# A change to a kernel

A Trainium2 kernel in raw Bass. Each change is traced through the code before it is run; then its result is given, and at the end why.

## The inputs

From the reference program:

~~~python
D_MODEL = 1024
BATCH = 1
SEQ = 256
DEPTH = 2
NORM_EPS = 1e-6
CONV_WIDTH = 4
DN_HEADS = 4
DN_HEAD_DIM = 128
DN_WIDTH = DN_HEADS * DN_HEAD_DIM
DN_CHUNK = 64
MB_HEADS = 4
MB_HEAD_DIM = 128
MB_WIDTH = MB_HEADS * MB_HEAD_DIM
MB_BLOCK = 256
MB_TOP_K = 3
MB_QUERY_BLOCK = 16
MB_SCALE = MB_HEAD_DIM ** -0.5
ROPE_THETA = 500000.0
ROPE_DIMS = MB_HEAD_DIM // 4
LRU_WIDTH = 512
LRU_GROUPS = 8
LRU_GROUP_DIM = LRU_WIDTH // LRU_GROUPS
LRU_C = 8.0
N_BRANCH = 3
FFN_HIDDEN = -(-8 * D_MODEL // (3 * 256)) * 256
IN_SPLIT_WIDTHS = (DN_WIDTH, DN_WIDTH, DN_WIDTH, DN_WIDTH, DN_HEADS, DN_HEADS,
                   MB_WIDTH, MB_WIDTH, MB_WIDTH, LRU_WIDTH, LRU_WIDTH, N_BRANCH * D_MODEL)
IN_COLS = sum(IN_SPLIT_WIDTHS)
kernel_name = 'hybrid_deltanet_moba_rglru_block'
~~~

The reference program's inputs, by name, type and shape:

~~~text
x: float32 [1, 256, 1024]
norm_mix: float32 [2, 1024]
w_in: float32 [2, 1024, 7688]
b_gate: float32 [2, 3072]
dn_conv: float32 [2, 4, 1536]
dn_a_log: float32 [2, 4]
dn_dt_bias: float32 [2, 4]
dn_norm: float32 [2, 128]
dn_out: float32 [2, 512, 1024]
mb_out: float32 [2, 512, 1024]
lru_conv_w: float32 [2, 4, 512]
lru_conv_b: float32 [2, 512]
lru_w_r: float32 [2, 8, 64, 64]
lru_b_r: float32 [2, 512]
lru_w_i: float32 [2, 8, 64, 64]
lru_b_i: float32 [2, 512]
lru_lambda: float32 [2, 512]
lru_out: float32 [2, 512, 1024]
w_o: float32 [2, 1024, 1024]
norm_ffn: float32 [2, 1024]
ffn_in: float32 [2, 1024, 5632]
ffn_down: float32 [2, 2816, 1024]
norm_final: float32 [1024]
~~~

## The kernel

This version passes the check below. Parts that the changes do not touch are left out, as marked.

~~~python
from contextlib import ExitStack
import numpy as np
import concourse.bass as bass
from concourse import mybir
F32 = mybir.dt.float32
F32R = mybir.dt.float32r
I32 = mybir.dt.int32
ALU = mybir.AluOpType
ACT = mybir.ActivationFunctionType
AX = mybir.AxisListType.X
P = 128
D = 1024
T = 256
L = 2
HEADS = 4
HD = 128
# ... lines 17 to 20 left out
KT = D // P
HALF = 1024
C_IN = 30
# ... lines 24 to 27 left out
CH = C_IN + C_Y + C_WO + C_FFN
NH = 2 * CH
FFN0 = C_IN + C_Y + C_WO
RING = 5
AHEAD = RING - 1
ROOT = -27.0 / 1024
MV0 = 26
CONVS, LX = (2, 3, 0, 1, 4, 5), (12, 13)
AT = {2: 4, 6: 6, 3: 8, 7: 10, 0: 12, 8: 14, 1: 16, 9: 18, 4: 20, 14: 22, 5: 24, 12: 30, 13: 32, 15: 34}
# ... lines 37 to 42 stand in the diff
def _place(names):
    at = 0
    for name, n in names:
        OFF[name] = at
        at += n
    return at
NPAR = _place([("conv", 16 * TAPS), ("convb", 4), ("br", 4), ("bi", 4), ("lam", 4),
               ("dnorm", 1), ("alog", 4), ("dtb", 4), ("wr", 512), ("wi", 512)])
# ... lines 51 to 62 left out
    def up(self, step=None, layer=None):
        self.n += 1
        if step is not None:
            self.mark(step, layer)
        return self.sem, 1
    def mark(self, step, layer=None):
        self.new[self.layer if layer is None else layer, step] = self.n
    def at(self, layer, step):
        return self.sem, self.marks.get((layer, step), 1)
    def last(self, back=0):
        return self.sem, self.n - back
def build(nc, wstream, params, gbias, consts, norms, final, x_in, ident_in, ab_in, mixture, turned, out, known):
    ctx = ExitStack()
    with ctx:
        def sb(name, shape, dt=F32):
            return ctx.enter_context(nc.sbuf_tensor(name, shape, dt))
        def sem(name):
            return ctx.enter_context(nc.semaphore(name))
        raw = sb("raw", [P, RING, HALF])
# ... lines 82 to 89 stand in the diff
        con = sb("con", [P, NCON])
        ident = sb("ident", [P, P])
        par = sb("par", [P, NPAR])
        nrm = sb("nrm", [P, 2 * L * KT])
        tmp = sb("tmp", [P, 2, 2 * T])
        tmq = sb("tmq", [P, 2 * T])
        Tm = sb("Tm", [P, 8, SUB])
        Rm = sb("Rm", [P, 8, SUB])
        Rs = sb("Rs", [P, 4, SUB])
        inv = sb("inv", [P, 8, P])
        attnT = sb("attnT", [P, 8, P])
        Vb = sb("Vb", [P, 8, HD])
        Kend = sb("Kend", [P, HEADS, HD])
        small = sb("small", [P, 308])
        wab = sb("wab", [P, KT, 16], F32R)
        rab = sb("rab", [P, L, KT, 8])
        bank = [ctx.enter_context(nc.psum_tensor(f"bank{i}", [P, 512], F32)) for i in range(8)]
# ... lines 107 to 114 left out
        PE = Signal(sem("tensor_done"), "pe", known)
        DV = Signal(sem("vector_done"), "dv", known)
        AC = Signal(sem("scalar_done"), "ac", known)
# ... lines 118 to 122 left out
        def p_(name, i=0, n=1, p=slice(0, P)):
            return par[p, OFF[name] + i:OFF[name] + i + n]
        sm = {}
        at = 0
# ... lines 127 to 134 left out
        def tiles(t, n, p=slice(0, P)):
            return proj[p, t:t + n, :]
        def flat(ap):
            return ap.rearrange("p a b -> p (a b)")
# ... lines 139 to 146 left out
        ROT, AB, E1, NC, N01, CM, XM = 48, 44, 36, 40, 42, 44, 46
# ... lines 148 to 150 left out
        XC, TR, TI, A0, UU, HS = 12, 8, 0, 24, 20, 12
# ... lines 152 to 174 left out
        CONV_AT = tuple(AT[c] + 2 for c in CONVS)
        NM = L * NH
        def raw_of(m):
            return raw[:, m % RING, :]
        def whi_of(m):
            return whi[:, m % RING, :]
        def wlo_of(m):
            return wlo[:, m % RING, :]
# ... lines 183 to 186 left out
        def gate_tiles(e, t):
            return flat(tiles(TG + 4 * e + 2 * t, 2))
        def mix_tiles(t, hf):
            return flat(tiles(MIX + 4 * t + 2 * hf, 2))
        def mix_turned(hf, i):
# ... lines 192 to 205 stand in the diff
            return flat(tiles(HID + 2 * (j % 2), 2)) if by_transfer(j) else bank[3][:, :]
        def hid_count(l, j):
            return l * (PAIRS - 2) + j
        def xt_of(kt, t):
            return bank[6 + kt // 4][:, (kt % 4) * P:(kt % 4 + 1) * P] if t else bank[kt // 2][:, (kt % 2) * P:(kt % 2 + 1) * P]
# ... lines 211 to 213 left out
        def _(sp):
            def load(m):
                if m >= RING:
                    sp.wait_ge(*DV.at("w", ("lo", m - RING)))
                sp.dma_start(raw_of(m), wstream[m // 2, :, (m % 2) * HALF:(m % 2 + 1) * HALF]).then_inc(loaded_raw[m % RING], 16)
# ... lines 219 to 230 left out
            for l in range(L):
# ... lines 232 to 234 left out
                for k in range(NH):
                    j, r = divmod(k - 2 * FFN0 - 6, 6)
                    if r == 0 and by_transfer(j):
                        for t in range(2):
                            sp.wait_ge(*DV.at(l, ("hid32", j, t)))
                            for a in range(4):
                                sp.dma_start(turned[j % 2, :, :, t * P + 32 * a:t * P + 32 * a + 32].rearrange("b c r -> c b r"),
                                             proj[32 * a:32 * a + 32, TH + 2 * (j % 2) + t, :].rearrange("c (b r) -> c b r", r=32)).then_inc(written_hid, 16)
                    if r == 1 and by_transfer(j):
                        sp.wait_ge(written_hid, 128 * hid_count(l, j))
                        sp.dma_start(proj[:, HID + 2 * (j % 2):HID + 2 * (j % 2) + 2, :],
                                     turned[j % 2].rearrange("(f b) c t -> (b c) f t", f=2)).then_inc(loaded_hid, 16)
                    if k == 70:
                        for t in range(2):
                            sp.wait_ge(*DV.at(l, ("mix32", t)))
                            for a in range(4):
                                sp.dma_start(mixture[:, :, t * P + 32 * a:t * P + 32 * a + 32].rearrange("b c r -> c b r"),
                                             flat(tiles(MIX32 + 2 * t, 2, slice(32 * a, 32 * a + 32))).rearrange("c (b r) -> c b r", r=32)).then_inc(written_mix, 16)
                        sp.wait_ge(written_mix, 128 * (l + 1))
                        sp.dma_start(tiles(MIXT, 4), mixture.rearrange("(f b) c t -> (b c) f t", f=4)).then_inc(loaded_mix, 16)
                    if l * NH + k + RING < NM:
                        load(l * NH + k + RING)
# ... lines 257 to 268 left out
        def _(pe):
            def products(dst, wcol, m, hi, lo, first, last):
                pe.matmul(dst, whi_of(m)[:, wcol], hi, start=first, stop=False, skip_group_check=True)
                pe.matmul(dst, whi_of(m)[:, wcol], lo, start=False, stop=False, skip_group_check=True)
                return pe.matmul(dst, wlo_of(m)[:, wcol], hi, start=False, stop=last, skip_group_check=True)
            def wait_split(l, k):
# ... lines 275 to 286 stand in the diff
                for t in range(2):
                    tok = slice(t * P, (t + 1) * P)
                    for i in range(2):
                        kt, col = (k % 2) * 2 + i, slice(i * 512, (i + 1) * 512)
                        dst, hi, lo = bank[base + t][:, :], bhi[:, 4 * br + kt, tok], blo[:, 4 * br + kt, tok]
                        pe.matmul(dst, hi, whi_of(m)[:, col], start=kt == 0, stop=False, skip_group_check=True)
                        pe.matmul(dst, hi, wlo_of(m)[:, col], start=False, stop=False, skip_group_check=True)
                        ins = pe.matmul(dst, lo, whi_of(m)[:, col], start=False, stop=kt == 3, skip_group_check=True)
                ins.then_inc(*PE.up(("bulk", k)))
            def by_tokens(l, k, hi, lo, first):
                m = l * NH + k
                for t in range(2):
                    tok = slice(t * P, (t + 1) * P)
                    for c in range(2):
                        dst, col = bank[4 + 2 * t + c][:, :], slice(c * 512, (c + 1) * 512)
                        pe.matmul(dst, hi[:, tok], whi_of(m)[:, col], start=first, stop=False, skip_group_check=True)
                        pe.matmul(dst, hi[:, tok], wlo_of(m)[:, col], start=False, stop=False, skip_group_check=True)
                        ins = pe.matmul(dst, lo[:, tok], whi_of(m)[:, col], start=False, stop=False, skip_group_check=True)
                ins.then_inc(*PE.up(("bulk", k)))
            def by_tokens_last(l, k, hi, lo, between):
                for t in range(2):
                    tok = slice(t * P, (t + 1) * P)
                    for h in range(2):
                        m = l * NH + k - 1 + h
                        for c in range(2):
                            dst, col = bank[4 + 2 * t + c][:, :], slice(c * 512, (c + 1) * 512)
# ... lines 313 to 317 left out
                        if t == 1 and h == 0:
                            ins.then_inc(*PE.up(("bulk", k - 1)))
                            between()
                PE.mark(("bulk", k))
            def gate_up_first(l, k, q, between):
                for t in range(2):
                    tok = slice(t * P, (t + 1) * P)
                    for h in range(2):
                        m = l * NH + k - 1 + h
                        for n in range(2):
                            kt, col = 2 * (q - 1 + h) + n, slice(n * 512, (n + 1) * 512)
                            pe.wait_ge(*DV.at(l, ("ffn", "lo", t, kt)))
                            dst = gu_bank(0, t)[:, :]
# ... lines 331 to 335 left out
                        if t == 1 and h == 0:
                            ins.then_inc(*PE.up(("bulk", k - 1)))
                    if q == 3:
                        ins.then_inc(*PE.up(("gu", 0, t)))
                if q < 3:
                    ins.then_inc(*PE.up(("bulk", k)))
                else:
                    PE.mark(("bulk", k))
            def gate_up(l, k, j, q):
                m = l * NH + k
                for t in range(2):
# ... lines 347 to 350 left out
                    for n in range(2):
                        kt, col = 2 * q + n, slice(n * 512, (n + 1) * 512)
                        dst = gu_bank(j, t)[:, :]
# ... lines 354 to 358 left out
                if q < 3:
                    ins.then_inc(*PE.up(("bulk", k)))
# ... lines 361 to 375 left out
            def down_half(l, k, j, q, t):
                m, b, tok = l * NH + k, 2 * (j % 2) + q, slice(t * P, (t + 1) * P)
                for c in range(2):
                    dst, col = bank[4 + 2 * t + c][:, :], slice(c * 512, (c + 1) * 512)
# ... lines 380 to 385 left out
            def last_group(l):
                j = PAIRS - 1
                for t in range(2):
                    i = 2 * j - 2 + t
                    pe.wait_ge(*DV.at(l, ("hid", 1 + (i - 3) // 2, (i - 3) % 2)))
                    for q in range(4):
# ... lines 392 to 396 left out
                        elif t == 1:
                            ins.then_inc(*PE.up(("bulk", LASTK + q)))
# ... lines 399 to 409 left out
                for q in range(2):
                    down_half(l, LASTK + 4 + q, j - 1, q, 1).then_inc(*PE.up(("bulk", LASTK + 4 + q)))
                pe.wait_ge(*DV.at(l, ("hidden", j, 1)))
                down_half(l, LASTK + 6, j, 0, 1).then_inc(*PE.up(("bulk", LASTK + 6)))
# ... lines 414 to 419 left out
            def x_transpose(l, step, t):
                for c in range(2):
# ... lines 422 to 427 left out
                    for kt in range(4 * c, 4 * c + 4):
# ... lines 429 to 431 left out
                        if kt % 2:
                            ins.then_inc(*PE.up((step, "xT", t, kt // 2)))
            def token_half(l, k, q, t, dst):
                m, tok = l * NH + k, slice(t * P, (t + 1) * P)
                for n in range(2):
                    kt, col = 2 * q + n, slice(n * 512, (n + 1) * 512)
                    if k < 4:
                        pe.wait_ge(*DV.at(l, ("mix", "lo", t, kt)))
# ... lines 440 to 443 left out
            def z_in_turns(l):
                for q, t in ((0, 0), (1, 0), (0, 1), (1, 1), (2, 0), (2, 1), (3, 0), (3, 1)):
# ... lines 446 to 450 left out
                    elif t == 1:
                        ins.then_inc(*PE.up(("bulk", q)))
# ... lines 453 to 455 left out
            def z_tokens(l):
                for t in range(2):
                    for q in range(4):
# ... lines 459 to 463 left out
                        elif t == 1:
                            ins.then_inc(*PE.up(("bulk", q)))
                        if t == 0 and q == 2:
                            x_transpose(l, "mix", 1)
                PE.mark(("bulk", 3))
            def mv_tokens(l, k):
# ... lines 470 to 476 left out
                if q < 3:
                    ins.then_inc(*PE.up(("bulk", k)))
                else:
                    PE.mark(("bulk", k))
            def gate_tokens(l, k):
                e, q = divmod(k - GATE0, 4)
                for t in range(2):
                    if q == 0:
                        if e > 1:
                            pe.wait_ge(*DV.at(l, ("gate", e - 2, t)))
# ... lines 487 to 493 stand in the diff
                if q < 3:
                    ins.then_inc(*PE.up(("bulk", k)))
                else:
                    PE.mark(("bulk", k))
            def turn_mixed(l, hf):
                for t in range(2):
                    pe.wait_ge(*DV.at(l, ("mixf", hf, t)))
                    for f in range(4):
                        ins = pe.transpose(mix_turned(hf, f // 2)[:, (f % 2) * T + t * P:(f % 2) * T + (t + 1) * P],
                                           mix_tiles(t, hf)[:, f * P:(f + 1) * P], ident[:, :])
                ins.then_inc(*PE.up(("mixT", hf)))
            def exact(dst, lhsT, rhs, start=True, stop=True):
                return pe.matmul(dst, lhsT, rhs, start=start, stop=stop, skip_group_check=True)
            def turn(b, j, src):
                return pe.transpose(b3(b + j // 4, 4)[:, j % 4, :], src, ident[:, :])
            def side(l, k):
                if k == 3:
                    pe.wait_ge(*DV.at(l, "wab"))
                    for kt in range(KT):
                        pe.matmul(bank[3][0:16, 0:T], wab[:, kt, :], ahi[:, kt, :], start=kt == 0, stop=False, skip_group_check=True)
                        ins = pe.matmul(bank[3][0:8, 0:T], wab[:, kt, 0:8], alo[:, kt, :], start=False, stop=kt == KT - 1, skip_group_check=True)
# ... lines 515 to 650 left out
                if k in (40, 42):
                    w = "wi" if k == 40 else "wr"
                    if k == 40:
                        pe.wait_ge(*DV.at(l, ("xc", 1)))
# ... lines 655 to 674 left out
            for l in range(L):
# ... lines 676 to 678 left out
                for k in range(NH):
                    c, half = divmod(k, 2)
# ... lines 681 to 693 left out
                    if MV0 <= k < MV0 + 4:
                        mv_tokens(l, k)
                        side(l, k)
                    elif GATE0 <= k < 2 * C_IN:
                        gate_tokens(l, k)
# ... lines 699 to 708 stand in the diff
                        if half == 0:
                            if i == 0:
                                pe.wait_ge(*DV.at(l, ("gate", 4, 1)))
                                pe.wait_ge(*DV.at(l, "dn_out"))
                            if i == 1:
# ... lines 714 to 719 left out
                    elif c < FFN0:
                        i = k - 2 * (C_IN + C_Y)
# ... lines 722 to 725 left out
                        if i < KT - 2:
                            by_tokens(l, k, ahi[:, i, :], alo[:, i, :], i == 0)
                        if i == 1:
                            turn_mixed(l, 1)
                        if i == KT - 1:
# ... lines 731 to 749 left out
        def _(act):
            def hi(m):
                act.wait_ge(*landed(m))
                if m >= RING:
                    act.wait_ge(*PE.at((m - RING) // NH, ("bulk", (m - RING) % NH)))
                act.copy(whi_of(m), raw_of(m)).then_inc(*AC.up(("hi", m), "w"))
# ... lines 756 to 758 left out
            def x_round(l, step, nidx, t, kts):
                tok = slice(t * P, (t + 1) * P)
                for kt in kts:
                    if kt % 2 == 0:
                        act.wait_ge(*PE.at(l, (step, "xT", t, kt // 4 * 2 + 1 if t else kt // 2)))
                    act.activation(ahi[:, kt, tok], xt_of(kt, t), ACT.Copy,
                                   scale=nrm[:, nidx * KT + kt:nidx * KT + kt + 1]).then_inc(*AC.up((step, "hi", t, kt // 2)))
            def x_scaled(l, t):
                act.wait_ge(*DV.at(l, ("mix", "nr", t)))
                act.activation(flat(tiles(XS + 4 * t, 2)), x[:, t, 0:512], ACT.Copy, scale=sm["nr"][:, t:t + 1]).then_inc(*AC.up(("xs", t)))
# ... lines 769 to 786 left out
            def mix_norm(l):
# ... lines 788 to 790 left out
                hi(l * NH + 1)
                x_scaled(l, 0)
                hi(l * NH + 2)
                x_round(l, "mix", 2 * l, 0, range(KT))
# ... lines 795 to 797 left out
                hi(l * NH + 3)
                x_scaled(l, 1)
                x_round(l, "mix", 2 * l, 1, range(KT))
            def ffn_norm(l):
                for t in range(2):
                    x_round(l, "ffn", 2 * l + 1, t, range(KT))
                for t in range(2):
                    squares("ffn", t)
            def wab_hi(l):
                if l == 0:
                    act.wait_ge(loaded_ab, 16)
                act.copy(wab[:, :, 0:8], rab[:, l, :, :]).then_inc(*AC.up("wabh"))
            def squares(step, t):
# ... lines 811 to 832 stand in the diff
                    wab_hi(l)
                if k == 3:
                    act.wait_ge(loaded_par, l * 16 + 16)
                    act.activation(sm["anex"], p_("alog", 0, 4), ACT.Exp).then_inc(*AC.up("anex"))
                if k == 5:
                    act.wait_ge(*DV.at(l, "aabs"))
                    act.activation(sm["e"], sm["vabs"], ACT.Exp, scale=-1.0).then_inc(*AC.up())
                    act.activation(sm["bcol"], sm["bcol"], ACT.Tanh, scale=0.5).then_inc(*AC.up("aexp"))
                if k - 1 in CONV_AT:
                    c = CONV_AT.index(k - 1)
                    act.wait_ge(*DV.at(l, ("conv", c)))
                    act.activation(tmq[:, :], tmp[:, c % 2, :], ACT.Tanh, scale=0.5).then_inc(*AC.up(("tanh", c)))
                if k == 12:
                    act.wait_ge(*PE.at(l, "gbc"))
                    for g in range(8):
                        act.activation(wide(E1, 4)[:, g, :], b3(4 + g // 4, 4)[:, g % 4, :], ACT.Identity, bias=sm["gneg"][:, g:g + 1]).then_inc(*AC.up("dif"))
# ... lines 849 to 852 left out
                if k in (13, 21):
                    name, b, turned = ("ssk", 6, "kT") if k == 13 else ("ssq", 2, "qT")
                    act.wait_ge(*PE.at(l, turned))
# ... lines 856 to 859 left out
                if k == 16:
                    act.wait_ge(*DV.at(l, "kb"))
                    act.wait_ge(*AC.at(l, "decays"))
                    for g in range(8):
                        act.activation(wide(E1, 4)[:, g, :], wide(E1, 4)[:, g, :], ACT.Copy, scale=sm["kb"][:, g:g + 1]).then_inc(*AC.up("decay"))
                    act.wait_ge(*AC.at(l, "decay"))
                    for h in range(HEADS):
                        act.activation(Kend[:, h, :], b3(6 + h // 2, 4)[:, 2 * h % 4, :], ACT.Copy, scale=wide(E1, 4)[:, 2 * h, P - 1:P]).then_inc(*AC.up("kend"))
                if 20 <= k <= 29 and k % 2 == 0:
                    act.wait_ge(*DV.at(l, ("level", (k - 20) // 2)))
                    for a, pa in halves:
                        act.copy(Rs[other[a], :, :], Rm[pa, 4:8, :]).then_inc(*AC.up())
                    act.wait_ge(*PE.at(l, ("X", (k - 20) // 2)))
                    for b, gs in enumerate(quads):
                        act.copy(mat(XM)[:, gs, :], b3(4 + b, 8)[:, gs, :]).then_inc(*AC.up(("xcopy", (k - 20) // 2)))
                if k == 30:
                    act.wait_ge(*DV.at(l, "blocks"))
                    act.copy(Rs[lower, :, :], inv[upper, 4:8, SUB:P]).then_inc(*AC.up())
                    act.wait_ge(*PE.at(l, "XN"))
                    for pa, gs in ((upper, quads[0]), (lower, quads[1])):
                        act.copy(mat(XM)[pa, gs, :], b3(4, 8)[pa, gs, :]).then_inc(*AC.up("xn"))
                if k == 33:
                    act.wait_ge(*PE.at(l, "state"))
                    act.copy(flat(tiles(S1, 2)), bank[5][:, :]).then_inc(*AC.up("state"))
                if k == 29:
                    act.wait_ge(*PE.at(l, "vT"))
# ... lines 886 to 899 stand in the diff
                        act.copy(flat(tiles(VTOK + 2 * t, 2)), bank[6 + t][:, :]).then_inc(*AC.up(("mv", t)))
                if k == 33:
                    act.wait_ge(*DV.at(l, "rowmax"))
                    pr = flat(tiles(PR, 6))
                    for g in range(8):
                        a, b = (g * P, g * P + P) if g < 4 else (512 + (g - 4) * T, 512 + (g - 3) * T)
                        act.activation(pr[:, a:b], pr[:, a:b], ACT.Exp, bias=sm["mx"][:, g:g + 1], scale=HD ** -0.5,
                                       accum_out=sm["rs"][:, g:g + 1]).then_inc(*AC.up())
                    AC.mark("exp")
                if k == 32:
                    act.wait_ge(*PE.at(l, ("vn", 0)))
                    act.copy(flat(tiles(VN0, 2)), bank[7][:, :]).then_inc(*AC.up(("vn", 0)))
                if k == 36:
                    act.wait_ge(*PE.at(l, "pT"))
                    for i in range(3):
                        act.copy(flat(tiles(PT + 2 * i, 2)), bank[(2, 3, 5)[i]][:, :]).then_inc(*AC.up("pcopy"))
                if k == 38:
                    act.wait_ge(*PE.at(l, "pv"))
                    for i in range(2):
                        act.copy(flat(bhi[:, 4 + 2 * i:6 + 2 * i, :]), bank[2 + i][:, :]).then_inc(*AC.up())
                    AC.mark("mbhi")
                if k == 4:
                    for t in range(2):
                        act.wait_ge(*PE.at(l, ("z", t)))
                        act.activation(flat(tiles(ZT + 2 * t, 2)), bank[4 + t][:, :], ACT.Tanh, scale=0.5).then_inc(*AC.up(("tz", t)))
                if k == 37:
                    act.wait_ge(*PE.at(l, ("vn", 1)))
                    act.copy(flat(tiles(VN1, 2)), bank[7][:, :]).then_inc(*AC.up(("vn", 1)))
                if k in (41, 43):
                    w, dst, bias = ("wi", TI, "bih") if k == 41 else ("wr", TR, "brh")
                    act.wait_ge(*PE.at(l, w))
                    for t in range(2):
                        act.activation(proj[:, dst + t, :], bank[2][:, t * T:(t + 1) * T], ACT.Tanh,
                                       bias=sm[bias][:, t:t + 1], scale=0.5).then_inc(*AC.up())
                    for t in range(2, 4):
                        for a, pa in halves:
                            act.activation(proj[pa, dst + t, :], bank[3][other[a], (t - 2) * T:(t - 1) * T], ACT.Tanh,
                                           bias=sm[bias][pa, t:t + 1], scale=0.5).then_inc(*AC.up())
# ... lines 938 to 946 left out
                if k == 44:
                    act.wait_ge(*AC.last())
                    for t in range(4):
                        act.activation(proj[:, A0 + t, :], proj[:, TR + t, :], ACT.Exp,
                                       bias=sm["sp4n"][:, t:t + 1], scale=sm["sp4n"][:, t:t + 1]).then_inc(*AC.up())
                if k == 45:
                    act.wait_ge(*AC.last())
                    for t in range(4):
                        act.activation(proj[:, TR + t, :], proj[:, TR + t, :], ACT.Tanh,
                                       bias=sm["sp2"][:, t:t + 1], scale=sm["sp2"][:, t:t + 1]).then_inc(*AC.up())
                    AC.mark("a0")
                if k == 43:
                    act.wait_ge(*PE.at(l, "oT"))
                    for i in range(2):
                        act.activation(flat(bhi[:, 2 * i:2 * i + 2, :]), bank[4 + i][:, :], ACT.Copy, scale=sm["nwh"]).then_inc(*AC.up(("dnhi", i)))
# ... lines 962 to 967 left out
                if k == 53:
                    act.wait_ge(*DV.at(l, "gelu_in"))
                    act.activation(tiles(TI, 4), tiles(TI, 4), ACT.Tanh, scale=float(np.sqrt(2 / np.pi))).then_inc(*AC.up("gelu_t"))
                if k == 56:
                    act.wait_ge(*DV.at(l, "lru_f"))
                    act.activation(bhi[:, 8:12, :], tiles(TI, 4), ACT.Copy, scale=0.25).then_inc(*AC.up("lruhi"))
                if k > GATE0 + 4 and (k - GATE0) % 4 == 1 and (k - GATE0 - 5) // 4 < 6:
                    e = (k - GATE0 - 5) // 4
                    act.wait_ge(*DV.at(l, ("gate", e, 1)))
                    act.activation(tiles(TG + 4 * e, 4), tiles(TG + 4 * e, 4), ACT.Tanh, scale=0.5).then_inc(*AC.up(("gate", e)))
                if k in (70, 74):
                    hf = int(k == 74)
                    if hf:
                        act.wait_ge(*PE.at(l, ("mixT", 1)))
                    else:
# ... lines 983 to 989 stand in the diff
                    if k == 2 * FFN0 + ffn_done(j):
                        if j == 0:
                            act.wait_ge(*DV.at(l, "scales"))
                        for t in range(2):
                            act.wait_ge(*PE.at(l, ("gu", j, t)))
                            act.activation(proj[:, TH + 2 * (j % 2) + t, :], gu_bank(j, t)[:, 0:256], ACT.Tanh,
                                           scale=sm["hr"][:, t:t + 1]).then_inc(*AC.up(("ftanh", j, t)))
                    if k == 2 * FFN0 + ffn_turned(j):
# ... lines 998 to 1001 left out
                        act.copy(flat(bhi[:, 2 * (j % 2):2 * (j % 2) + 2, :]), hid_turned(j)).then_inc(*AC.up(("hidhi", j)))
            def last_group(l):
                j, first = PAIRS - 1, l * NH + LASTK + 4
                def tanh(t):
                    act.wait_ge(*PE.at(l, ("gu", j, t)))
                    act.activation(proj[:, TH + 2 * (j % 2) + t, :], gu_bank(j, t)[:, 0:256], ACT.Tanh,
                                   scale=sm["hr"][:, t:t + 1]).then_inc(*AC.up(("ftanh", j, t)))
                def hidhi(t):
                    act.wait_ge(*PE.at(l, ("hT", j, t)))
                    act.copy(bhi[:, 2 * (j % 2):2 * (j % 2) + 2, t * P:(t + 1) * P],
# ... lines 1012 to 1015 left out
                act.copy(flat(bhi[:, 2 * ((j - 1) % 2):2 * ((j - 1) % 2) + 2, :]), hid_turned(j - 1)).then_inc(*AC.up(("hidhi", j - 1)))
# ... lines 1017 to 1041 left out
            for t in range(2):
# ... lines 1043 to 1047 left out
                act.activation(x[:, t, 0:512], flat(tiles(XW + 2 * t, 2)), ACT.Copy,
                               scale=sm["nr"][:, t:t + 1]).then_inc(*AC.up(("out", t)))
        @block.vector
        def _(dv):
            def step(ins, name=None):
                ins.then_inc(*DV.up(name))
                return DV.n
            def settle(back=0):
                dv.wait_ge(*DV.last(back))
            def lo(m):
                dv.wait_ge(*AC.at("w", ("hi", m)))
                dv.tensor_tensor(wlo_of(m), raw_of(m), whi_of(m), ALU.subtract).then_inc(*DV.up(("lo", m), "w"))
# ... lines 1060 to 1096 left out
            def conv(l, srcs, dsts, ws, done):
                for s in (1, 2, 3):
                    for i in range(2):
                        if s > 1:
                            settle(1)
                        step(dv.scalar_tensor_tensor(out=dsts[i][:, s:T], in0=srcs[i][:, 0:T - s], scalar=par[:, ws[i] + 3 - s:ws[i] + 4 - s],
                                                     in1=dsts[i][:, s:T], op0=ALU.mult, op1=ALU.add), done)
            def x_add(l, step_name, k, t, c):
                dv.wait_ge(*PE.at(l - 1 if step_name == "mix" else l, ("acc", k, t, c)))
                cols = slice(c * 512, (c + 1) * 512)
                step(dv.tensor_tensor(x[:, t, cols], bank[4 + 2 * t + c][:, :], x[:, t, cols], ALU.add), (step_name, "x", t, c))
            def x_split(l, name, nidx, t, kts):
                tok = slice(t * P, (t + 1) * P)
                for kt in kts:
                    if kt % 2 == 0:
                        dv.wait_ge(*AC.at(l, (name, "hi", t, kt // 4 * 2 + 1 if t else kt // 2)))
# ... lines 1113 to 1162 left out
            def mix_update(l):
# ... lines 1164 to 1175 left out
                lo(l * NH + 2)
                root(l, 1)
                x_scaled(l, 1)
                lo(l * NH + 3)
                split(1, *range(KT))
            def last_update():
# ... lines 1182 to 1189 left out
                for t in range(2):
                    x_add(L, "mix", NH - 1, t, 0)
                    x_add(L, "mix", NH - 1, t, 1)
                    settle(1)
                    weigh(t)
                    root(L, t)
                    weighed(t)
            def rnorm(l, name):
# ... lines 1198 to 1203 stand in the diff
                    dv.wait_ge(loaded_par, l * 16 + 16)
                    step(dv.tensor_scalar(sm["v"][:, 0:4], p_("lam", 0, 4), -1.0, None, ALU.mult))
                    step(dv.tensor_scalar(sm["brh"], p_("br", 0, 4), 0.5, None, ALU.mult))
                    step(dv.tensor_scalar(sm["bih"], p_("bi", 0, 4), 0.5, None, ALU.mult))
                    step(dv.tensor_scalar(sm["nwh"], p_("dnorm"), 0.5, None, ALU.mult))
                    dv.wait_ge(*AC.at(l, "anex"))
                    step(dv.tensor_scalar(sm["anex"], sm["anex"], -1.0, None, ALU.mult))
                if k == 4:
                    dv.wait_ge(*PE.at(l, "ab"))
                    step(dv.tensor_copy(proj[0:16, AB, :], bank[3][0:16, 0:T]), "abrows")
                if k == 5:
                    dv.wait_ge(*PE.at(l, "abT"))
                    ab = bank[3][:, T:T + 16].rearrange("p (m j h) -> p j h m", m=2, j=2)
                    az, bz = (a.rearrange("p (h m) -> p h m", m=2) for a in (sm["v"][:, 4:12], sm["bcol"]))
                    step(dv.tensor_copy(bz, ab[:, 1]))
                    step(dv.tensor_tensor(az, ab[:, 0], each(p_("dtb", 0, 4), 2), ALU.add))
# ... lines 1220 to 1238 left out
                if k - 2 in CONV_AT:
                    c = CONV_AT.index(k - 2)
                    dv.wait_ge(*AC.at(l, ("tanh", c)))
                    step(dv.scalar_tensor_tensor(out=flat(tiles(2 * CONVS[c], 2)), in0=tmq[:, :], scalar=1.0, in1=tmp[:, c % 2, :],
                                                 op0=ALU.add, op1=ALU.mult), ("silu", c))
# ... lines 1244 to 1250 stand in the diff
                        dv.wait_ge(*AC.at(l, ("tz", t)))
                        step(dv.scalar_tensor_tensor(out=flat(tiles(TZ + 2 * t, 2)), in0=flat(tiles(ZT + 2 * t, 2)), scalar=1.0,
                                                     in1=bank[4 + t][:, :], op0=ALU.add, op1=ALU.mult), ("zs", t))
                if k == 15:
                    dv.wait_ge(*AC.at(l, "ssk"))
# ... lines 1256 to 1265 left out
                if k == 17:
                    dv.wait_ge(*PE.at(l, "kk"))
                    dv.wait_ge(*AC.at(l, "decay"))
                    for b in range(2):
                        gs = slice(4 * b, 4 * b + 4)
                        for a, pa in halves:
                            cs = slice(SUB * a, SUB * a + SUB)
# ... lines 1273 to 1338 left out
                                                         op0=ALU.mult, op1=ALU.mult), "gated")
                if k == 44:
                    for i in range(2):
                        dv.wait_ge(*AC.at(l, ("dnhi", i)))
                        step(dv.scalar_tensor_tensor(out=flat(blo[:, 2 * i:2 * i + 2, :]), in0=bank[4 + i][:, :], scalar=sm["nwh"],
# ... lines 1344 to 1350 stand in the diff
                    dv.wait_ge(*DV.at(l, ("shuffle", k == 25)))
                    step(dv.tensor_tensor(proj[:, r, :], proj[:, r, :], c_("cos", 256), ALU.mult))
                    step(dv.tensor_tensor(proj[:, r + 1, :], proj[:, r + 1, :], c_("sin", 256), ALU.mult), ("cossin", k == 25))
# ... lines 1354 to 1360 stand in the diff
                             ("rope", int(k == 29)))
                if k == 32:
                    dv.wait_ge(*PE.at(l, "scores"))
                    pr = flat(tiles(PR, 6))
                    p0 = pr[:, 0:512].rearrange("p (h k) -> p h k", h=4)
                    step(dv.tensor_tensor(p0, b3(6, 4), over(c_("causal", 128), 4), ALU.add))
                    for b in range(2):
# ... lines 1368 to 1370 left out
                        step(dv.tensor_tensor(p1[:, :, P:T], s1[:, :, P:T], over(c_("causal", 128), 2), ALU.add), "masked")
# ... lines 1372 to 1379 left out
                if k == 34:
# ... lines 1381 to 1387 left out
                    step(dv.tensor_tensor(p1, p1, each(sm["rs"][:, 4:8], T), ALU.mult), "probs")
                if k == 39:
                    dv.wait_ge(*AC.at(l, "mbhi"))
                    for i in range(2):
                        step(dv.tensor_tensor(flat(blo[:, 4 + 2 * i:6 + 2 * i, :]), bank[2 + i][:, :],
                                              flat(bhi[:, 4 + 2 * i:6 + 2 * i, :]), ALU.subtract), "mb_out")
# ... lines 1394 to 1400 stand in the diff
                    step(dv.scalar_tensor_tensor(out=tiles(TI, 4), in0=tiles(TI, 4), scalar=1.0, in1=tiles(XC, 4),
                                                 op0=ALU.add, op1=ALU.mult))
                if k == 47:
                    dv.wait_ge(*AC.at(l, "a0"))
                    settle()
# ... lines 1406 to 1416 left out
                if k == 50:
                    dv.wait_ge(*DV.at(l, "lru_uv"))
                    for t in range(4):
                        step(dv.tensor_tensor_scan(proj[:, HS + t, :], proj[:, A0 + t, :], proj[:, HSM + t, :], 0.0, ALU.mult, ALU.add))
# ... lines 1421 to 1441 left out
                c = k // 2 - 1 - C_IN
                if k % 2 == 0 and 0 <= c < C_Y:
                    hf, br = divmod(c, 3)
                    e = 2 * br + hf
                    dv.wait_ge(*PE.at(l, ("bulk", k - 1)))
                    dv.wait_ge(*AC.at(l, ("gate", e)))
                    for t in range(2):
                        step(dv.scalar_tensor_tensor(out=gate_tiles(e, t) if br else mix_tiles(t, hf), in0=gate_tiles(e, t), scalar=1.0,
                                                     in1=bank[y_bank(c) + t][:, :], op0=ALU.add, op1=ALU.mult), ("y", c))
                    if br:
                        for t in range(2):
                            settle(1)
                            step(dv.tensor_tensor(mix_tiles(t, hf), mix_tiles(t, hf), gate_tiles(e, t), ALU.add), ("mixf", hf, t))
                            if hf == 0 and br == 2:
                                settle()
                                step(dv.transpose(flat(tiles(MIX32 + 2 * t, 2)), mix_tiles(t, 0)), ("mix32", t))
                if k in (70, 74):
                    hf = int(k == 74)
# ... lines 1460 to 1467 stand in the diff
                for j in range(PAIRS):
                    if k == 2 * FFN0 + ffn_done(j):
                        for t in range(2):
                            th = proj[:, TH + 2 * (j % 2) + t, :]
                            dv.wait_ge(*AC.at(l, ("ftanh", j, t)))
                            step(dv.scalar_tensor_tensor(out=th, in0=th, scalar=1.0, in1=gu_bank(j, t)[:, 0:256], op0=ALU.add, op1=ALU.mult))
                            settle()
                            step(dv.scalar_tensor_tensor(out=proj[:, HID + 2 * (j % 2) + t, :], in0=th, scalar=sm["s2r"][:, t:t + 1],
                                                         in1=gu_bank(j, t)[:, 256:512], op0=ALU.mult, op1=ALU.mult), ("hid", j, t))
                            if by_transfer(j):
                                settle()
                                step(dv.transpose(th, proj[:, HID + 2 * (j % 2) + t, :]), ("hid32", j, t))
                    if k == 2 * FFN0 + ffn_turned(j):
                        b = slice(2 * (j % 2), 2 * (j % 2) + 2)
                        dv.wait_ge(*AC.at(l, ("hidhi", j)))
                        step(dv.tensor_tensor(flat(blo[:, b, :]), hid_turned(j), flat(bhi[:, b, :]).bitcast(F32), ALU.subtract), ("hidden", j))
            HSM = UU
            def last_group(l):
                j, first = PAIRS - 1, l * NH + LASTK + 4
                def hid(t):
                    th = proj[:, TH + 2 * (j % 2) + t, :]
# ... lines 1489 to 1543 left out
def _columns(w):
    return np.concatenate([w[:, :, 0:1536], w[:, :, 2056:4616], w[:, :, 1536:2048], w[:, :, 4616:]], axis=2)
def _constants():
# ... lines 1547 to 1552 left out
    half = HD // 8
# ... lines 1554 to 1567 left out
def kernel(x, norm_mix, w_in, b_gate, dn_conv, dn_a_log, dn_dt_bias, dn_norm, dn_out, mb_out,
# ... lines 1569 to 1572 left out
    A = np.asarray
    win = A(w_in)
    turned = win.copy()
    for base in (2056, 2568):
        for h in range(HEADS):
# ... lines 1578 to 1584 stand in the diff
    ys = ys.transpose(0, 4, 1, 3, 2, 5).reshape(L, C_Y, P, 2 * HALF)
    wo = A(w_o).reshape(L, C_WO, 2, P, D).transpose(0, 1, 3, 2, 4).reshape(L, C_WO, P, 2 * HALF)
    fi = A(ffn_in).reshape(L, 2, 4, P, 2, PAIRS, 256).transpose(0, 5, 1, 3, 2, 4, 6).reshape(L, PAIRS, 2, P, 2 * HALF)
    fd = A(ffn_down).reshape(L, PAIRS, 2, P, D).transpose(0, 1, 3, 2, 4).reshape(L, PAIRS, P, 2 * HALF)
    for l in range(L):
        s = stream[l * CH:(l + 1) * CH]
        s[0:2], s[MV0 // 2:MV0 // 2 + 2] = z[l], mv[l]
        for c in FM:
            s[AT[c] // 2] = wi[l][c]
        s[GATE0 // 2:C_IN] = gates[l]
        s[C_IN:C_IN + C_Y] = ys[l]
        s[C_IN + C_Y:FFN0] = wo[l]
# ... lines 1597 to 1603 left out
    def tiled(a, n):
        return A(a).reshape(L, n, P).transpose(0, 2, 1)
    cw = np.concatenate([A(dn_conv), A(lru_conv_w)], 2).reshape(L, TAPS, 16, P)
    put("conv", cw.transpose(0, 3, 2, 1).reshape(L, P, 64))
    put("convb", tiled(lru_conv_b, 4))
# ... lines 1609 to 1640 left out
~~~

## The check

Each version is built for the chip and then run in the instruction-level simulator with its race detector on. The run must end, and the outputs must be finite and agree with the reference within bounds. A version can fail by a data race, a semaphore race, a deadlock, NaN or inf, wrong values, a read of memory that it has not written, or a refusal by the build. The simulator fills memory that was never written with NaN and refuses most reads of bytes that still belong to an earlier tile.

## Change 1, to the kernel above

~~~diff
--- before.py
+++ after.py
@@ -37,6 +37,8 @@
 GATE0 = 36
 FM = sorted(AT, key=AT.get)
 CHUNK = {AT[c] // 2: c for c in FM}
+SUMMED = CONVS + LX + (14, 15)
+COPIED = (6, 7, 8, 9)
 TQ, TK, TV, TMQ, TMK, TMV, TLX, TLY, TZ, TG = 0, 4, 8, 12, 16, 20, 24, 28, 32, 36
 NT = 60
 OFF = {}
@@ -82,8 +84,8 @@
         whi = sb("whi", [P, RING, HALF], F32R)
         wlo = sb("wlo", [P, RING, HALF], F32R)
         x = sb("x", [P, 2, D])
-        ahi = sb("ahi", [P, KT, T], F32R)
-        alo = sb("alo", [P, KT, T], F32R)
+        parts = sb("parts", [P, KT, 2, T], F32R)
+        ahi, alo = parts[:, :, 0, :], parts[:, :, 1, :]
         proj = sb("proj", [P, NT, T])
         bhi = sb("bhi", [P, 12, T], F32R)
         blo = sb("blo", [P, 12, T], F32R)
@@ -192,14 +194,12 @@
             return bank[i][:, :] if hf else flat(tiles(MIXT + 2 * i, 2))
         def gu_bank(j, t):
             return bank[(2 * j - 2 + t) % 3 if j else 4 + t]
-        def in_bank(c):
-            return bank[FM.index(c) % 2]
-        def in_copied(c):
-            if c in CONVS:
-                return DV, ("conv", CONVS.index(c))
-            if c in LX:
-                return DV, ("xc", LX.index(c))
-            return AC, ("in", c)
+        def in_tile(c, n):
+            return 56 + 2 * (CONVS.index(c) % 2) + n if c in CONVS else 2 * c + n
+        def emptied(c, n):
+            return (DV, ("sum", c, n)) if c in SUMMED else (AC, ("in", c, n))
+        def finished(chunks, k):
+            return [(c, n) for c in chunks for n in range(2) if AT[c] + 1 + n == k]
         def by_transfer(j):
             return 1 <= j < PAIRS - 1
         def hid_turned(j):
@@ -275,12 +275,14 @@
                 pe.wait_ge(*DV.at("w", ("lo", l * NH + k)))
             def cols(j):
                 return slice(j * P, (j + 1) * P)
-            def by_output(l, k, dst, start_kt):
-                for i in range(4):
-                    kt = start_kt + i
-                    for n in range(2):
-                        ins = products(dst[:, n * T:(n + 1) * T], cols(2 * i + n), l * NH + k,
-                                       ahi[:, kt, :], alo[:, kt, :], kt == 0 and n == 0, kt == KT - 1)
+            def by_output(l, k, c, n):
+                m, main = l * NH + k, bank[n][:, 0:T]
+                for kt in range(KT):
+                    if c in SUMMED:
+                        pe.matmul(bank[n][:, :], whi_of(m)[:, cols(kt)], flat(parts[:, kt, :, :]), start=kt == 0, stop=kt == KT - 1, skip_group_check=True)
+                        ins = pe.matmul(main, wlo_of(m)[:, cols(kt)], ahi[:, kt, :], start=False, stop=kt == KT - 1, skip_group_check=True)
+                    else:
+                        ins = products(main, cols(kt), m, ahi[:, kt, :], alo[:, kt, :], kt == 0, kt == KT - 1)
                 ins.then_inc(*PE.up(("bulk", k)))
             def y_half(l, k, base):
                 br, m = (k // 2 - C_IN) % 3, l * NH + k
@@ -487,7 +489,7 @@
                         elif e == 1:
                             pe.wait_ge(*(AC.at(l, ("vn", 1)) if t else DV.at(l, "o1")))
                         else:
-                            pe.wait_ge(*(AC.at(l, ("in", 15)) if t else DV.at(l, ("xc", 1))))
+                            pe.wait_ge(*DV.at(l, ("sum", 15, t)))
                     ins = token_half(l, k, q, t, gate_bank(e, t)[:, :])
                     if q == 3:
                         ins.then_inc(*PE.up(("gate", e, t)))
@@ -699,10 +701,10 @@
                         side(l, k)
                     elif c < C_IN:
                         n = FM.index(CHUNK[c])
-                        if n > 1 and half == 0:
-                            by, name = in_copied(FM[n - 2])
+                        if n:
+                            by, name = emptied(FM[n - 1], half)
                             pe.wait_ge(*by.at(l, name))
-                        by_output(l, k, bank[n % 2], 4 * half)
+                        by_output(l, k, FM[n], half)
                         side(l, k)
                     elif c < C_IN + C_Y:
                         i = c - C_IN
@@ -811,22 +813,32 @@
                 act.activation(flat(tiles(JUNK + 4 * t, 4)), x[:, t, :], ACT.Square,
                                accum_out=sm["ss"][:, t:t + 1]).then_inc(*AC.up((step, "sq", t)))
             def taps(l, k):
+                for c, n in finished(COPIED, k):
+                    rows = slice(32 * (2 * (c % 2) + n), 32 * (2 * (c % 2) + n) + 32)
+                    act.wait_ge(*PE.at(l, ("bulk", k - 1)))
+                    act.copy(proj[:, in_tile(c, n), :], bank[n][:, 0:T]).then_inc(*AC.up())
+                    act.copy(proj[rows, ROT + 2 * (c // 8), :], bank[n][rows, 0:T]).then_inc(*AC.up(("in", c, n)))
+                for c, n in finished(SUMMED, k):
+                    act.wait_ge(*PE.at(l, ("bulk", k - 1)))
+                    if c in CONVS[2:]:
+                        act.wait_ge(*DV.at(l, ("conv", CONVS.index(c) - 2)))
+                    act.copy(proj[:, in_tile(c, n), :], bank[n][:, T:2 * T]).then_inc(*AC.up(("small", c, n)))
                 if k in CONV_AT:
                     c = CONV_AT.index(k)
-                    act.wait_ge(*PE.at(l, ("bulk", k - 1)))
                     if c >= 2:
                         act.wait_ge(*DV.at(l, ("silu", c - 2)))
                     for i in range(2):
-                        act.activation(tmp[:, c % 2, i * T:(i + 1) * T], in_bank(CONVS[c])[:, i * T:(i + 1) * T], ACT.Copy,
+                        act.wait_ge(*DV.at(l, ("sum", CONVS[c], i)))
+                        act.activation(tmp[:, c % 2, i * T:(i + 1) * T], proj[:, in_tile(CONVS[c], i), :], ACT.Copy,
                                        scale=p_("conv", TAPS * (2 * CONVS[c] + i) + 3)).then_inc(*AC.up(("tap", c)))
                 if k in (AT[12] + 2, AT[13] + 2):
                     c = CHUNK[k // 2 - 1]
-                    act.wait_ge(*PE.at(l, ("bulk", k - 1)))
                     if c == 12:
                         act.wait_ge(*PE.at(l, "scores"))
                     for i in range(2):
                         t = 2 * (c - 12) + i
-                        act.activation(proj[:, XC + t, :], in_bank(c)[:, i * T:(i + 1) * T], ACT.Identity, bias=p_("convb", t),
+                        act.wait_ge(*DV.at(l, ("sum", c, i)))
+                        act.activation(proj[:, XC + t, :], proj[:, in_tile(c, i), :], ACT.Identity, bias=p_("convb", t),
                                        scale=p_("conv", TAPS * (12 + t) + 3)).then_inc(*AC.up(("xtap", c - 12)))
             def side(l, k):
                 if k == 0:
@@ -886,14 +898,6 @@
                     act.wait_ge(*DV.at(l, "vsc"))
                     for g in range(8):
                         act.activation(Vb[:, g, :], b3(2 + g // 4, 4)[:, g % 4, :], ACT.Copy, scale=sm["vsc"][:, g:g + 1]).then_inc(*AC.up("vb"))
-                if k in (AT[6] + 2, AT[7] + 2, AT[8] + 2, AT[9] + 2, AT[14] + 2, AT[15] + 2):
-                    c = CHUNK[k // 2 - 1]
-                    act.wait_ge(*PE.at(l, ("bulk", k - 1)))
-                    if c < 10:
-                        for i in range(2):
-                            rows = slice(32 * (2 * (c % 2) + i), 32 * (2 * (c % 2) + i) + 32)
-                            act.copy(proj[rows, ROT + 2 * (c // 8), :], in_bank(c)[rows, i * T:(i + 1) * T]).then_inc(*AC.up(("rows", c)))
-                    act.copy(flat(tiles(2 * c, 2)), in_bank(c)[:, :]).then_inc(*AC.up(("in", c)))
                 if k == MV0 + 4:
                     for t in range(2):
                         act.wait_ge(*PE.at(l, ("mv", t)))
@@ -983,7 +987,7 @@
                         act.wait_ge(loaded_mix, 16 * (l + 1))
                     for i in range(2):
                         q = 2 * hf + i
-                        act.activation(flat(ahi[:, 2 * q:2 * q + 2, :]), mix_turned(hf, i), ACT.Copy, scale=0.5).then_inc(*AC.up(("mixhi", q)))
+                        act.activation(ahi[:, 2 * q:2 * q + 2, :], mix_turned(hf, i).rearrange("p (k t) -> p k t", k=2), ACT.Copy, scale=0.5).then_inc(*AC.up(("mixhi", q)))
                 if k == 2 * FFN0:
                     ffn_norm(l)
                 for j in range(PAIRS):
@@ -1198,6 +1202,9 @@
                 dv.wait_ge(*AC.at(l, (name, "sq", 1)))
                 rsqrt(l, sm["ss"], sm["nr"], 2, 1.0 / D, EPS, (name, "nr"))
             def side(l, k):
+                for c, n in finished(SUMMED, k):
+                    dv.wait_ge(*AC.at(l, ("small", c, n)))
+                    step(dv.tensor_tensor(proj[:, in_tile(c, n), :], bank[n][:, 0:T], proj[:, in_tile(c, n), :], ALU.add), ("sum", c, n))
                 if k == 0:
                     wab_lo(l)
                 if k == 5:
@@ -1244,7 +1251,7 @@
                 if k in CONV_AT:
                     c = CONV_AT.index(k)
                     dv.wait_ge(*AC.at(l, ("tap", c)))
-                    conv(l, [in_bank(CONVS[c])[:, i * T:(i + 1) * T] for i in range(2)], [tmp[:, c % 2, i * T:(i + 1) * T] for i in range(2)],
+                    conv(l, [proj[:, in_tile(CONVS[c], i), :] for i in range(2)], [tmp[:, c % 2, i * T:(i + 1) * T] for i in range(2)],
                          [OFF["conv"] + TAPS * (2 * CONVS[c] + i) for i in range(2)], ("conv", c))
                 if k == 5:
                     for t in range(2):
@@ -1344,7 +1351,7 @@
                                                      in1=flat(bhi[:, 2 * i:2 * i + 2, :]).bitcast(F32), op0=ALU.mult, op1=ALU.subtract), "dn_out")
                 if k in (13, 23):
                     r = ROT + 2 * (k == 23)
-                    dv.wait_ge(*AC.at(l, ("rows", 7 if k == 13 else 9)))
+                    dv.wait_ge(*AC.at(l, ("in", 7 if k == 13 else 9, 1)))
                     step(dv.stream_shuffle(proj[:, r + 1, :], proj[:, r, :], [(i + 16) % 32 for i in range(32)]), ("shuffle", k == 23))
                 if k in (14, 25):
                     r = ROT + 2 * (k == 25)
@@ -1354,7 +1361,7 @@
                 if k in (15, 29):
                     r = ROT + 2 * (k == 29)
                     dv.wait_ge(*DV.at(l, ("cossin", k == 29)))
-                    dv.wait_ge(*AC.at(l, ("in", 7 if k == 15 else 9)))
+                    dv.wait_ge(*AC.at(l, ("in", 7 if k == 15 else 9, 1)))
                     for h in range(HEADS):
                         rows = slice(32 * h, 32 * h + 32)
                         step(dv.tensor_tensor(proj[rows, (TMQ if k == 15 else TMK) + h, :], proj[rows, r, :], proj[rows, r + 1, :], ALU.add),
@@ -1394,7 +1401,7 @@
                 if k in (AT[12] + 2, AT[13] + 2):
                     c = CHUNK[k // 2 - 1]
                     dv.wait_ge(*AC.at(l, ("xtap", c - 12)))
-                    conv(l, [in_bank(c)[:, i * T:(i + 1) * T] for i in range(2)], [proj[:, XC + 2 * (c - 12) + i, :] for i in range(2)],
+                    conv(l, [proj[:, in_tile(c, i), :] for i in range(2)], [proj[:, XC + 2 * (c - 12) + i, :] for i in range(2)],
                          [OFF["conv"] + TAPS * (2 * c - 12 + i) for i in range(2)], ("xc", c - 12))
                 if k == 43:
                     dv.wait_ge(*AC.at(l, "tanh_i"))
@@ -1460,8 +1467,8 @@
                     for i in range(2):
                         q = 2 * hf + i
                         dv.wait_ge(*AC.at(l, ("mixhi", q)))
-                        step(dv.scalar_tensor_tensor(out=flat(alo[:, 2 * q:2 * q + 2, :]), in0=mix_turned(hf, i), scalar=0.5,
-                                                     in1=flat(ahi[:, 2 * q:2 * q + 2, :]).bitcast(F32), op0=ALU.mult, op1=ALU.subtract),
+                        step(dv.scalar_tensor_tensor(out=alo[:, 2 * q:2 * q + 2, :], in0=mix_turned(hf, i).rearrange("p (k t) -> p k t", k=2), scalar=0.5,
+                                                     in1=ahi[:, 2 * q:2 * q + 2, :].bitcast(F32), op0=ALU.mult, op1=ALU.subtract),
                              ("mixed", q))
                 if k == 2 * FFN0:
                     ffn_update(l)
@@ -1578,7 +1585,7 @@
             head = win[:, :, base + P * h:base + P * h + P]
             turned[:, :, base + P * h:base + P * h + P] = np.roll(head, 32 * h, axis=2)
     stream = np.zeros((L * CH, P, 2 * HALF), np.float32)
-    wi = _columns(turned).reshape(L, KT, P, C_IN, 256).transpose(0, 3, 2, 1, 4).reshape(L, C_IN, P, 2 * HALF)
+    wi = _columns(turned).reshape(L, KT, P, C_IN, 2, P).transpose(0, 3, 2, 4, 1, 5).reshape(L, C_IN, P, 2 * HALF)
     z, mv = (win[:, :, a:a + 512].reshape(L, 2, 4, P, 512).transpose(0, 1, 3, 2, 4).reshape(L, 2, P, 2 * HALF) for a in (1536, 3080))
     gates = win[:, :, 4616:].reshape(L, 2, 4, P, 6, 512).transpose(0, 4, 1, 3, 2, 5).reshape(L, 12, P, 2 * HALF)
     ys = np.stack([A(dn_out), A(mb_out), A(lru_out)], 1).reshape(L, 3, 4, P, 2, 512)
~~~

### Trace

1. The hunks, in order.
   - `SUMMED`, `COPIED`: two tuples of chunk numbers.
   - `parts [P, KT, 2, T]` F32R replaces `ahi` and `alo`, which become strided views of it. The bytes are equal.
   - `in_bank`/`in_copied` give way to `in_tile`, `emptied` and `finished` (proj tiles 56..59 or 2c+n).
   - `by_output`: half n makes 128 outputs over all 8 kt into `bank[n]`. For `SUMMED` it writes 512 columns.
   - `gate_tokens`: e = 0 waits for `("sum", 15, t)`.
   - PE loop: the wait is now on the previous chunk, same half.
   - ACT `taps`: copies out of banks 0 and 1, with taps from proj. The old block in `side` is removed.
   - Mixture rounding: 3-D views, on ACT and DVE.
   - DVE `side`: the sum comes first; conv sources are in proj; the waits on `("rows", ...)` and `("in", c)` become `("in", c, 1)`.
   - Host: `wi` is re-laid.

2. Weights. The reshape is `(L, KT, P, C_IN, 2, P)` with transpose (0,3,2,4,1,5), giving (L, C_IN, P, half, kt, col). Half n is 8 x 128 = 1024 columns, and `load(m)` takes `(m % 2) * HALF`. `cols(kt)` is kt*128..kt*128+127. Chunk c, half n therefore holds outputs 256c+128n, with every kt. This agrees with `by_output`.

3. Accumulation. For c = 2, n = 0, kt = 0, the matmul to `bank[0][:, :]` has start True and clears the bank's bits. Columns 0..255 get whi*hi and 256..511 get whi*lo. Then `wlo` with `ahi` adds to 0..255 with start False. At kt = 7 both carry stop; the Trainium skill says the last flag changes nothing on the chip. The sum of the two halves is the old three products. The output is 512 fp32, one bank, and the moving operand is 512 wide, which is legal. `flat(parts[:, kt, :, :])` is contiguous. For `COPIED`, the three `products` go to columns 0..255 with start at kt = 0.

4. Bank reuse on PE. FM is 2,6,3,7,0,8,1,9,4,14,5,12,13,15. At k = 4 and 5 there is no wait: are banks 0 and 1 free? They held x transposes of t = 0 (kt 0..3). The products read `alo` for all tokens, made by the DVE split of those banks after ACT's rounding. `token_half` waits for `("mix", "lo", t, kt)` before k = 4, so the readers are done.
   At k = 6 (c = 6, half 0) PE waits for `("sum", 2, 0)`; at k = 7 for `("sum", 2, 1)`; at k = 8 for `("in", 6, 0)`, and so on. The sum follows `("small", c, n)`, so both readers of the bank are covered. `("in", c, n)` sits on the second of the two ACT copies, and the counter covers the first. At k = 30 the wait is for `("sum", 5, 0)`, long done. At k = 36 the gate waits for `("sum", 15, t)`, matching bank t: the old waits named chunk 13 (index 12, bank 0) for t = 0 and chunk 15 (index 13, bank 1) for t = 1.

5. Bank collisions. At k = 5 ACT reads bank 0 after `("bulk", 4)` while PE writes bank 1. DVE reads bank 0 only after ACT's `small`. ACT's next copy is from bank 1, after `("bulk", 5)`. No two engines share a bank unordered.

6. Conv tiles. Chunk index i uses tiles 56+2*(i%2)+n. Index 2 (c = 0, AT 12) at k = 13 waits for `("conv", 0)`, whose mark is the last of its six steps at k = 6, and conv waited for both taps. Index 5 (c = 5) at k = 25 and 26 waits for conv 3, made at k = 18. ACT taps wait for `("sum", ..., i)`. DVE's conv reads sums made on the same engine: does a wait cover that? It waits for `("tap", c)`, and ACT emitted that after waiting for both sums, so the order holds.

7. Other users of the new tiles. Gate 5 takes 56..59 (`TG + 20`); its tokens start at k = 56, after conv use ends at k = 26. The previous layer's readers finish before `("bulk", 4)`. Chunks 12 and 13 put sums in tiles 24..27 at k = 31..34; `A0` = 24 is written at k = 44, after both `xc` convs. The definitions of `ZT`, `PR`, `PT`, `S1`, `VN0`, `JUNK` are left out, so overlap with them cannot be excluded or shown. Chunks 14 and 15 keep tiles 28..31, and 6..9 keep 12..19.

8. Rotary rows. Chunk 7 finishes at k = 11 and 12; the shuffle at k = 13 waits for `("in", 7, 1)`. Since the counter is cumulative, this covers chunk 6 too (k = 7, 8). Chunk 9 finishes at k = 19 and 20, and the shuffle is at k = 23. The rope add at k = 15 and 29 waits for the same mark and thereby for the full copies it overwrites. Row slices start at 0, 32, 64 or 96.

9. LY writer changed from ACT to DVE. Do later readers still wait? The gelu lines are partly left out. By k = 50 DVE has waited for `DV.at(l, "lru_uv")`, a count far above the sum at k = 36, and ACT's `gelu_t` waits for `"gelu_in"`. This closes for what is printed.

10. Cycles. At k = 6 ACT copies `small(2, 1)` first, then waits for `("sum", 2, 1)`. DVE's `side(6)` begins with that sum, needing only `small`; then ACT taps and DVE convolves. PE at k = 7 waits for that sum, which needs only PE up to k = 5 among printed waits. At k = 32 `small(12, 1)` precedes ACT's wait for `"scores"`.
    Is there a cycle with the splits? `hi(m)` waits for the bulk five pieces back, and `lo(m)` waits for `hi(m)`. If ACT ran `taps(k)` before `hi(k+AHEAD)` while DVE ran `lo(k+AHEAD)` before `side(k)`, ACT's new wait on a same-step sum would block. Likewise, ACT's `side(5)` waits for `"aabs"`, so it must follow `taps(5)`. Those loops are left out, so neither is decided.

11. Operand shapes. `ahi[:, 2q:2q+2, :]` is [P, 2, 256] with stride 512, and `mix_turned(...)` is split to [P, 2, 256]. The bitcast keeps 4 bytes. DVE's sum takes one PSUM input and one SBUF input, with an exact in-place output at partition 0. The mixed operation has one PSUM input for hf = 1 and none for hf = 0. All legal.

12. Weighing. No printed line shows a fault. The riskiest new access is DVE's read of `bank[n]` against PE's next `start`; `emptied(FM[n - 1], half)` closes it. The remaining doubts are the unseen loop order and the unseen tile map. The forecast is a pass, with a hang and then a data race as the next possibilities.

Verdict before the run: it passes the check (chance of passing: 66 in 100).

### Result

The version passed the check. It also gave the right result on a Trainium2 chip.

## Why change 1 passed

A near version was refused by the build:

~~~text
AssertionError: tensor_tensor: in0 and in1 cannot both be in PSUM; an instruction reads at most one non-scalar input from PSUM (copy one to SBUF first)
  line 1639, in kernel: known = build(nc, *args, o, known)
  line 1049, in build: @block.vector
  line 1531, in _: side(l, k)
  line 1202, in side: step(dv.tensor_tensor(proj[:, in_tile(c, n), :], bank[n][:, 0:T], bank[n][:, T:2 * T], ALU.add), ("sum", c, n))
~~~

From that version to this one:

~~~diff
--- before.py
+++ after.py
@@ -819,4 +819,9 @@
                     act.copy(proj[:, in_tile(c, n), :], bank[n][:, 0:T]).then_inc(*AC.up())
                     act.copy(proj[rows, ROT + 2 * (c // 8), :], bank[n][rows, 0:T]).then_inc(*AC.up(("in", c, n)))
+                for c, n in finished(SUMMED, k):
+                    act.wait_ge(*PE.at(l, ("bulk", k - 1)))
+                    if c in CONVS[2:]:
+                        act.wait_ge(*DV.at(l, ("conv", CONVS.index(c) - 2)))
+                    act.copy(proj[:, in_tile(c, n), :], bank[n][:, T:2 * T]).then_inc(*AC.up(("small", c, n)))
                 if k in CONV_AT:
                     c = CONV_AT.index(k)
@@ -1199,6 +1204,6 @@
             def side(l, k):
                 for c, n in finished(SUMMED, k):
-                    dv.wait_ge(*PE.at(l, ("bulk", k - 1)))
-                    step(dv.tensor_tensor(proj[:, in_tile(c, n), :], bank[n][:, 0:T], bank[n][:, T:2 * T], ALU.add), ("sum", c, n))
+                    dv.wait_ge(*AC.at(l, ("small", c, n)))
+                    step(dv.tensor_tensor(proj[:, in_tile(c, n), :], bank[n][:, 0:T], proj[:, in_tile(c, n), :], ALU.add), ("sum", c, n))
                 if k == 0:
                     wab_lo(l)
~~~

`by_output` now writes a `SUMMED` chunk as two partial results in one bank: columns 0 to 255 hold whi·hi plus wlo·hi, and columns 256 to 511 hold whi·lo. They must be added. The easiest place to break was that addition.

The near version read `bank[n][:, 0:T]` and `bank[n][:, T:2 * T]` in one `tensor_tensor`, and the build refused that line: "in0 and in1 cannot both be in PSUM". The deciding rule comes from the message. The Trainium skill's PSUM page agrees: a VectorE instruction takes at most one tensor input from PSUM, and a second reads as zeros without an error. Unrefused, the sum would likely lose whi·lo on a chip (not run).

Here ACT's `act.copy(proj[:, in_tile(c, n), :], bank[n][:, T:2 * T])` moves one part to SBUF, so the addition has one PSUM input.

That copy adds a second bank reader and a new tile writer. `dv.wait_ge(*AC.at(l, ("small", c, n)))` puts the sum after it, so PE's wait for `("sum", c, n)` covers both readers. The wait for `("conv", CONVS.index(c) - 2)` keeps ACT from overwriting a tile that an earlier convolution still reads.

The trace in hindsight. Step 11 reached the deciding rule: "one PSUM input and one SBUF input". Steps 3 to 6 closed the flags, the reuse of the banks and the order of the new copies. 

Step 7 left the unseen tile map open and step 10 the unseen order of `hi`, `lo`, `taps` and `side`. The pass shows that neither fails in the checked run, and the correct chip result agrees for that run. Step 4 relied on `gate_bank`, whose definition is left out, when it matched the gate's waits to bank t. Step 9 also rested partly on left-out gelu lines.

To carry over. When a matmul's partial results are split across columns of one PSUM bank and a VectorE `tensor_tensor` adds them, check that only one tensor input is in PSUM. If a copy brings the other to SBUF, check that the bank's release covers that copy and that its target tile is no longer being read.
